# A change to a kernel

A Trainium2 kernel in raw Bass. Each change is traced through the code before it is run; then its result is given, and at the end why.

## The inputs

From the reference program:

~~~python
D_MODEL = 1024
BATCH = 1
SEQ = 256
DEPTH = 2
HEAD_DIM = 64
H_GDN = (3 * D_MODEL) // (8 * HEAD_DIM)
H_MOBA = D_MODEL // (4 * HEAD_DIM)
H_MLSTM = D_MODEL // HEAD_DIM - H_GDN - H_MOBA
W_GDN = H_GDN * HEAD_DIM
W_MOBA = H_MOBA * HEAD_DIM
W_MLSTM = H_MLSTM * HEAD_DIM
MIX_WIDTH = W_GDN + W_MOBA + W_MLSTM
CONV_WIDTH = 4
GDN_CHUNK = 64
MLSTM_CHUNK = 64
MOBA_BLOCK = 256
MOBA_TOPK = 3
MOBA_Q_BLOCK = 128
D_FF = 2816
N_SUB = 3
ALPHA = (2 * DEPTH) ** 0.25
BETA_INIT = (8 * DEPTH) ** -0.25
ADA_INIT = 0.1
LN_EPS = 1e-5
NORM_EPS = 1e-6
IN_SIZES = [3 * W_GDN, H_GDN, H_GDN, W_GDN,
            3 * W_MOBA,
            2 * W_MLSTM, W_MLSTM, H_MLSTM, H_MLSTM, W_MLSTM]
IN_SPLITS = [int(s) for s in np.cumsum(IN_SIZES)[:-1]]
D_IN = int(sum(IN_SIZES))
GRID_W = 64
CTX_LEN = 256
N_MIXERS = 4
Q_BLOCK = 128
ROPE_BASE = 10000.0
EPS = 1e-6
F32 = jnp.float32
MLA_HEADS = 16
MLA_Q_RANK = 384
MLA_KV_RANK = 256
MLA_NOPE = 64
MLA_ROPE = 32
MLA_V = 64
GLA_HEADS = 4
def setup_inputs(seed=0):
    out = dict(first_inputs(seed))
    for name, value in second_inputs(seed + 1).items():
        if name != "x":
            out[name + "_2"] = value
    return out
def setup_inputs(seed=0):
    import zlib
    import numpy as np
    out = dict(_drawn_inputs(seed))
    spreads = {}
    factors = {'ada_b': 3.015,
     'gdn_norm': 8.0,
     'mlstm_i_bias': 8.0,
     'mlstm_norm': 7.971,
     'ada_b_2': 2.808,
     'norm_g_2': 2.798,
     'mla_q_norm_2': 8.0,
     'mla_w_uq_2': 3.043,
     'mla_kv_norm_2': 8.0,
     'gla_b_gf_2': 7.374,
     'gla_b_gb_2': 8.0,
     'gla_o_norm_2': 5.885}
    for name, (base, spread) in spreads.items():
        noise = np.random.default_rng([zlib.crc32(name.encode()), seed]).standard_normal(out[name].shape)
        drawn = base * np.exp(spread * noise) if base else spread * noise
        out[name] = __import__('jax').numpy.asarray(drawn.astype(out[name].dtype))
    for name, factor in factors.items():
        out[name] = (out[name] * factor).astype(out[name].dtype)
    return out
~~~

## The kernel

This version passes the check below. Parts that the changes do not touch are left out, as marked.

~~~python
from contextlib import ExitStack
import numpy as np
import concourse.bass as bass
from concourse import mybir
ALU = mybir.AluOpType
ACT = mybir.ActivationFunctionType
AX = mybir.AxisListType
F32 = mybir.dt.float32
F32R = mybir.dt.float32r
P = 128
T = 256
D = 1024
KT = D // P
# ... lines 14 to 17 left out
LN_EPS, EPS = 1e-5, 1e-6
# ... lines 19 to 38 left out
FFN_ORDER = [c for p in range(FT // 2 + 1) for c in
             ((("w13", 2 * p), ("w13", 2 * p + 1)) if p < FT // 2 else ()) + ((("w2", p - 1),) if p else ())]
# ... lines 41 to 54 left out
for _name, _n in [("ident", 128), ("ones", 256), ("onehot", 64), ("blk", 128), ("pairs64", 6 * 64), ("halves", 448),
# ... lines 56 to 61 left out
QKV, MQK, VT, ROWS, COLT, SCR, NEW = 0, 3840, 4864, 6144, 7424, 7680, 18944
class Steps:
    def __init__(self, semaphore, found):
        self.semaphore, self.found, self.count = semaphore, found, 0
    def named(self, *key):
        self.count += 1
        if key:
            assert key not in self.found, key
            self.found[key] = (self.semaphore.name, self.count)
def build(nc, stream, cols_in, tab_in, wg_in, xt_in, ct_in, out, marks):
    found, order = {}, []
    with ExitStack() as ctx:
        def sb(name, shape, dtype=F32):
            return ctx.enter_context(nc.sbuf_tensor(name, shape, dtype))
# ... lines 76 to 80 left out
        ring = sb("ring", [P, RING, CHUNK])
        assert nc.sbuf_base == ring_at + 4 * RING * CHUNK
        res = sb("res", [P, KT, 2 * T])
        xa_at = next_at()
        xa = sb("xa", [P, KT, 2 * T])
        assert nc.sbuf_base == xa_at + 4 * KT * 2 * T
        tab = sb("tab", [P, NTAB])
        cols = sb("cols", [P, NCOLS])
        wk_at = next_at()
        wk = sb("wk", [P, WK])
        assert nc.sbuf_base == wk_at + 4 * WK
        sc = sb("sc", [P, 24])
        mod = sb("mod", [P, 2, 48])
# ... lines 94 to 99 stand in the diff
        xhi = nc.alloc_sbuf_tensor_at("xhi", [P, KT, T], F32R, offset=wk_at + 4 * NEW)
        xlo = nc.alloc_sbuf_tensor_at("xlo", [P, KT, T], F32R, offset=wk_at + 4 * (NEW + KT * T))
        hhi = nc.alloc_sbuf_tensor_at("hhi", [P, 4, T], F32R, offset=wk_at + 4 * (SCR + 8960))
        hlo = nc.alloc_sbuf_tensor_at("hlo", [P, 4, T], F32R, offset=wk_at + 4 * (SCR + 8960 + 4 * T))
        o_hi = nc.alloc_sbuf_tensor_at("o_hi", [P, 6, 2 * T], F32R, offset=wk_at + 4 * 20480)
        o_hi2 = nc.alloc_sbuf_tensor_at("o_hi2", [P, 2, 2 * T], F32R, offset=wk_at + 4 * 10240)
        PS = ctx.enter_context(nc.psum_tensor("ps", [P, 8, 512], F32))
        tensor_done, scalar_done = sem("tensor_done"), sem("scalar_done")
        vector_done, gpsimd_done = sem("vector_done"), sem("gpsimd_done")
        signals = {"tensor_done": tensor_done, "scalar_done": scalar_done, "vector_done": vector_done, "gpsimd_done": gpsimd_done}
        params_in, ones_in, tables_in = sem("params_in"), sem("ones_in"), sem("tables_in")
        tokens_in = sem("tokens_in")
# ... lines 112 to 114 left out
        def step(*key):
            return marks[key][1] if marks else 1
# ... lines 117 to 122 left out
        def bank(b, lo=0, hi=512):
            return PS[:, b, lo:hi]
# ... lines 125 to 134 left out
        def tiles(ap, n):
            return ap.rearrange("p (t n) -> p t n", n=n)
        def over(ap, k):
            return ap.unsqueeze(1).to_broadcast([ap.shape[0], k, ap.shape[1]])
# ... lines 139 to 142 left out
        ones = table("ones", 0, 128)
        blk = table("blk")
        XS = slice(T, 2 * T)
        CS = slice(0, T)
        ff_ax, ff_res, ff_cen, ff_sq = [W(SCR + 2048 * i, 2048) for i in range(4)]
# ... lines 148 to 157 left out
        zg, og = res[:, 0:3, CS], res[:, 3:6, CS]
# ... lines 159 to 186 left out
        sq2, xn2 = W(0, 4096), W(4096, 4096)
# ... lines 188 to 194 left out
        rs2 = W(16896, 1024)
        sq_c, sq_x = tiles(W(0, 2048), 256), tiles(W(2048, 2048), 256)
# ... lines 197 to 220 left out
            return 7 if li % 2 == 0 else 6
        GATE, SPLIT_MODS = 8, (0, 2, 5)
        MIXER_ADA = {0: 0, 1: 1, 3: 2, 4: 3, 6: 4, 8: 5, 10: 6, 11: 7}
        LATE_MODS = [(6, ch) for ch in range(GATE, 12)] + [(7, ch) for ch in range(GATE)]
# ... lines 225 to 231 stand in the diff
            return GATE + p // 2 if m in SPLIT_MODS and p % 2 and p < 8 else None
        def is_late(m, ch):
            return m in SPLIT_MODS and ch >= GATE
        def by_rows(m, ch):
            return m == 0 and ch < GATE
        def by_gpsimd(m, ch):
            return [0] if m in (2, 5) and ch < GATE else []
        def mod_acc(m, ch):
            if m == 7 or m == 6 and ch >= GATE:
# ... lines 241 to 246 left out
        def mod_before(m, ch):
            if is_late(m, ch):
                return (m, ch - 1) if ch > GATE else None
# ... lines 250 to 254 left out
            back = {6: 1}.get(m, 2)
            return (m, ch - back) if ch >= back else None
        def in_slot(m, ch):
            return m in (2, 5) and ch < GATE
        def hot_batch(m, ch):
            if by_rows(m, ch) or m in (2, 5) and ch < GATE:
# ... lines 261 to 266 left out
        def hot_place(m, ch, t, i):
            if is_late(m, ch):
                j = 2 * (ch - GATE) + t
# ... lines 270 to 272 left out
            return 2 * t + i, LATE_MODS.index((m, ch)) if (m, ch) in LATE_MODS else ch % GATE
# ... lines 274 to 283 left out
        def _(eng):
# ... lines 285 to 287 left out
            def mm(o, l, r, start, stop, free=False):
                last[0] = nc.tensor.matmul(o, l, r, start=start, stop=stop, skip_group_check=free)
# ... lines 290 to 317 left out
            def mod_cols(m, ch):
# ... lines 319 to 322 left out
                if batch is None and ch == 0 and m:
                    eng.wait_ge(vector_done, step("mod", m - 1))
                elif batch is not None and not quarters:
                    eng.wait_ge(vector_done, step("mod", batch[1]))
                for t in range(2):
                    for i in range(n):
                        data = mod_sum(m, ch, i)[:, P * t:P * t + P]
                        if batch is None:
                            mm(bank(7, 2 * ch + t, 2 * ch + t + 1), data, ones[:, 0:1], True, True)
                        else:
                            g, r = hot_place(m, ch, t, i)
                            mm(PS[32 * g:32 * g + 32, 7, 0:P], table("onehot", 31 - r, 32), data, g not in quarters, True, free=True)
# ... lines 335 to 339 left out
            def mod_turn(name, o, start=True):
                eng.wait_ge(vector_done, step("modrows", *name))
                mm(o, mod_rows[:, :], ident, start, True, free=True)
                last[0].then_inc(tensor_done, 1)
                done.named("modturn", *name)
            def ffn(l, f):
# ... lines 346 to 352 left out
                for p in range(12):
                    if p < FT // 2:
                        for j in (2 * p, 2 * p + 1):
                            hi, lo = take_halves("w13", l, f, j)
# ... lines 357 to 359 left out
                            if j == 0:
                                for k in range(KT):
                                    eng.wait_ge(scalar_done, step("xh", m, k))
                                    for half in range(2):
                                        mm(bank(b, 256 * half, 256 * half + 256), hi[:, k, P * half:P * half + P], xhi[:, k, :], k == 0 and half == 0, False, free=True)
                                for k in range(KT):
                                    for half in range(2):
                                        mm(bank(b, 256 * half, 256 * half + 256), lo[:, k, P * half:P * half + P], xhi[:, k, :], False, False, free=True)
                                for k in range(KT):
                                    eng.wait_ge(vector_done, step("xl", m, k))
                                    for half in range(2):
                                        mm(bank(b, 256 * half, 256 * half + 256), hi[:, k, P * half:P * half + P], xlo[:, k, :], False, k == KT - 1, free=True)
                            else:
                                for half in range(2):
                                    o, at = bank(b, 256 * half, 256 * half + 256), slice(P * half, P * half + P)
# ... lines 375 to 383 left out
                    if p >= 1:
                        hi, lo = take_halves("w2", l, f, p - 1)
                        def down(i, t):
# ... lines 387 to 389 left out
                            mm(o, hi[:, k, at], hhi[:, j % 4, :], j == 0 and t % 2 == 0, False, free=True)
                            mm(o, lo[:, k, at], hhi[:, j % 4, :], False, False, free=True)
                            mm(o, hi[:, k, at], hlo[:, j % 4, :], False, j == FT - 1, free=True)
# ... lines 393 to 397 left out
                        else:
                            for t in range(KT):
                                for i in range(2):
                                    if t == 0:
                                        eng.wait_ge(vector_done, step("h", m, 2 * p - 2 + i))
                                    down(i, t)
# ... lines 404 to 409 stand in the diff
                        found["down", m, j] = found["down", m, j - 1] = found["chunk", held[0]]
                    for ch in ada_of(m, p):
                        leave("ada", m + 1, ch)
                    if p and late_ada(m, p - 1):
                        mod_cols(m, late_ada(m, p - 1))
                    if m in SPLIT_MODS and p == 9:
                        mod_turn(("gates", m), bank(7, P, 2 * P), False)
                    if m in SPLIT_MODS and p == 10:
# ... lines 418 to 441 stand in the diff
                m = 3 * l + 1
                at = {"n": 0, "slot": 0}
                def head(ap, h, c=None):
                    a = ap[64 * (h % 2):64 * (h % 2) + 64, h // 2, :]
                    return a if c is None else a[:, P * c:P * c + P]
                def half(o, h):
# ... lines 448 to 462 left out
                def part(name):
# ... lines 464 to 470 left out
                    elif s - 2 in MOD_AT and MOD_AT[s - 2] == GATE - 1:
                        eng.wait_ge(vector_done, step("mod", m + 1))
# ... lines 473 to 502 left out
                    elif kind == "mo":
                        eng.wait_ge(*step_of("fread", m, 5))
                        for h in (2 * int(what), 2 * int(what) + 1):
                            o = half(beside(s, 256), h)
                            eng.wait_ge(scalar_done, step("mpt", m, h))
                            mm(o, vt[:, 0, 64 * h:64 * h + 64], m_pt[:, h, 0:256], True, False, free=True)
                            mm(o[:, P:T], vt[:, 1, 64 * h:64 * h + 64], m_pt[:, h, 256:384], False, True, free=True)
                    elif kind == "lm":
                        p = int(what)
                        for h in (2 * p, 2 * p + 1):
                            mm(half(beside(s, 256), h), each(ident[:, ROW_I + h:ROW_I + h + 1], 64)[:, 0, :], r_nm, True, True, free=True)
# ... lines 514 to 659 left out
                def tt(h, c):
                    return g_tt[:, P * (2 * h + c):P * (2 * h + c) + P]
# ... lines 662 to 742 left out
            def mla():
# ... lines 744 to 821 left out
                def turned(h):
                    eng.wait_ge(vector_done, step("pn", h))
                    if h == 0:
                        eng.wait_ge(vector_done, step("mod", 7))
# ... lines 826 to 857 left out
                for t in range(KT):
                    eng.wait_ge(vector_done, step("res", 5, t))
# ... lines 860 to 1230 left out
        def _(eng):
            eng.dma_start(cols[:, :], cols_in).then_inc(params_in, 16)
            eng.dma_start(tab[:, 0:HEAD], tab_in[:, 0:HEAD]).then_inc(ones_in, 16)
            mid = found["chunk_no", "w13", 1, 1, 4][1]
            wg_after = found["chunk_no", "gla_in", 0][1]
            rows = 0
            for n, tag in enumerate(order):
# ... lines 1238 to 1243 left out
                if n == GATE:
                    eng.dma_start(res[:, :, XS], xt_in.rearrange("(k p) t -> p k t", p=P)).then_inc(tokens_in, 16)
                if n == GATE + 5:
# ... lines 1247 to 1250 left out
                if n == mid:
                    eng.wait_ge(vector_done, step("oa_done", 4))
                    eng.wait_ge(vector_done, step("lh", 4, 2))
                    eng.dma_start(res[:, :, CS], ct_in.rearrange("(k p) t -> p k t", p=P)).then_inc(tokens_in, 16)
            for half in range(2):
                eng.wait_ge(vector_done, step("final", half))
                eng.dma_start(out.rearrange("(k p) t -> p k t", p=P)[:, 4 * half:4 * half + 4], tiles(ff_cen, 256)[:, 4 * half:4 * half + 4]).then_inc(out_stored, 16)
            eng.wait_ge(out_stored, 32)
        @block.scalar
        def _(eng):
            done = Steps(scalar_done, found)
            def act(o, i, f, *key, **kw):
                done.named(*key)
                return nc.scalar.activation(o, i, f, **kw)
            def one_table():
                nc.scalar.preload_act_table_set("natural_log_exp_and_others")
            def log_mean(o, sums, n, eps, *key):
                act(o, sums, ACT.Ln, *key, scale=1.0 / n, bias=col("eps", 0 if eps == LN_EPS else 1)).then_inc(scalar_done, 1)
            def root(ap, *key):
                eng.wait_ge(scalar_done, done.count)
                act(ap, ap, ACT.Exp, *key, scale=-0.5).then_inc(scalar_done, 1)
# ... lines 1272 to 1277 left out
            def whole(m, c):
# ... lines 1279 to 1281 left out
                elif m:
                    eng.wait_ge(tensor_done, step("acc", m - 1))
# ... lines 1284 to 1290 left out
            def modulate():
                m, x = 0, aux[:, 0, :]
                whole(m, 0)
                eng.wait_ge(tokens_in, 16)
                eng.wait_ge(vector_done, step("aux", m))
                highs(m, res[:, :, XS], x[:, 0:8], mod[:, 0, 0:8], range(KT))
# ... lines 1297 to 1299 left out
            def context(half):
                x = tiles(aux[:, 0, 0:32], 2)
                md = tiles(mod[:, 0, :], 2)
                eng.wait_ge(vector_done, step("aux", 6))
                for t in range(4 * half, 4 * half + 4):
                    eng.wait_ge(vector_done, step("xnc", half))
                    act(xa[:, t, CS], tiles(xn2, 512)[:, t, CS], ACT.Identity, "xc6", t, scale=x[:, t, 1:2], bias=md[:, t, 1:2]).then_inc(scalar_done, 1)
# ... lines 1307 to 1319 stand in the diff
                    one_table()
                for q in range(4):
                    eng.wait_ge(vector_done, step("cen", m, q))
                    act(ff_sq[:, 512 * q:512 * q + 512], ff_cen[:, 512 * q:512 * q + 512], ACT.Square, "sq", m, q).then_inc(scalar_done, 1)
                if m == 5:
                    context(0)
                eng.wait_ge(tensor_done, step("var", m))
                log_mean(ff_rstd, bank(5, 0, 256), D, LN_EPS, "ve", m)
                root(ff_rstd, "rstd", m)
# ... lines 1329 to 1332 left out
                if to_ffn:
                    for q in range(4):
                        eng.wait_ge(vector_done, step("xn", m, q))
                        highs(m + 1, tiles(ff_cen, 256), co[:, 16:24], co[:, 24:32], range(2 * q, 2 * q + 2))
                    for c in range(1, 4):
                        whole(m + 1, c)
                else:
                    for q in range(2):
                        eng.wait_ge(vector_done, step("xn", m, q))
                        affine(m, xa[:, :, XS], tiles(ff_cen, 256), co[:, 16:24], co[:, 24:32], range(2 * q, 2 * q + 2), ("xm_a0", "xm_a")[q], m + 1)
                g0_, b0_ = COLS["ln_g"][0] + 8 * m, COLS["ln_b"][0] + 8 * m
                affine(m, res[:, :, XS], tiles(ff_cen, 256), cols[:, g0_:g0_ + 8], cols[:, b0_:b0_ + 8], range(0, 4))
                eng.wait_ge(vector_done, step("xn", m, 3))
                affine(m, res[:, :, XS], tiles(ff_cen, 256), cols[:, g0_:g0_ + 8], cols[:, b0_:b0_ + 8], range(4, 8), "normed", m)
            def ffn(l, f):
# ... lines 1348 to 1351 left out
                act(tiles(ff_ax, 256), res[:, :, XS], ACT.Copy, "ax", m, scale=ALPHA).then_inc(scalar_done, 1)
                for c, (kind, j) in enumerate(FFN_ORDER):
                    if kind == "w13":
                        eng.wait_ge(tensor_done, step("ab", m, j))
                        if j >= 2:
                            eng.wait_ge(vector_done, step("hf", m, j - 2))
# ... lines 1358 to 1363 stand in the diff
                at = {"n": 0}
                def gate_or_copy(t, src, *key):
                    if t < 12:
                        act(zg[:, t - 9], src, ACT.Silu, *key).then_inc(scalar_done, 1)
                    elif t < 16:
# ... lines 1369 to 1375 left out
                def part(s):
# ... lines 1377 to 1406 left out
                    elif kind == "mo":
                        p = int(what)
                        eng.wait_ge(tensor_done, step("beside", m, s))
                        act(xa[:, 3 + p, CS], beside(s, 256), ACT.Copy, *key).then_inc(scalar_done, 1)
# ... lines 1411 to 1438 left out
                act(g_sq, W(QKV, 1536), ACT.Square, "l2sq", m).then_inc(scalar_done, 1)
# ... lines 1440 to 1478 left out
                act(o_sq, banks(4, 768), ACT.Square, "oa_sq", m).then_inc(scalar_done, 1)
# ... lines 1480 to 1486 left out
                act(l_sq, l_h, ACT.Square, "lsq", m).then_inc(scalar_done, 1)
# ... lines 1488 to 1491 left out
                act(tiles(ff_ax, 256), res[:, :, XS], ACT.Copy, "ax", m, scale=ALPHA).then_inc(scalar_done, 1)
                norm(m)
            def mla():
# ... lines 1495 to 1499 left out
                act(sq_x[:, 0:4], res[:, 0:4, XS], ACT.Square, "sqx", 0).then_inc(scalar_done, 1)
# ... lines 1501 to 1539 left out
                for n in range(5):
                    eng.wait_ge(tensor_done, step("in2", m, n))
                    act(cq[:, n], bank(n % 6), ACT.Copy, "in2_copy", m, n).then_inc(scalar_done, 1)
                    act(tiles(cq_sq, 512)[:, n], bank(n % 6), ACT.Square, "cqsq", n).then_inc(scalar_done, 1)
                    found["in2_read", m, n] = found["cqsq", n]
                eng.wait_ge(vector_done, step("kr"))
                act(k_h[64:96, :, :], over(k_rot[64:96, :], 8), ACT.Copy, "k_rope").then_inc(scalar_done, 1)
# ... lines 1547 to 1575 left out
            def gla():
                m = 7
                for t in range(KT):
                    eng.wait_ge(vector_done, step("res2", 6, t))
                    act(tiles(sq2, 512)[:, t], res[:, t, :], ACT.Square, "sq7", t).then_inc(scalar_done, 1)
# ... lines 1581 to 1587 left out
                for t in range(KT):
                    eng.wait_ge(vector_done, step("xn7", t))
                    act(xa[:, t, CS], tiles(xn2, 512)[:, t, CS], ACT.Identity, "xc", t, scale=x[:, t, 1:2], bias=md[:, t, 1:2]).then_inc(scalar_done, 1)
# ... lines 1591 to 1673 left out
                for half in range(2):
                    hs = slice(4 * half, 4 * half + 4)
                    act(whi_xa[:, hs, CS], xa[:, hs, XS], ACT.Copy, "gxh", half).then_inc(scalar_done, 1)
# ... lines 1677 to 1692 left out
                act(a_sq, banks(0, 2048), ACT.Square, "aosq").then_inc(scalar_done, 1)
# ... lines 1694 to 1709 left out
                for ch in range(4):
                    eng.wait_ge(vector_done, step("fres", ch))
                    act(ff_sq[:, 512 * ch:512 * ch + 512], ff_res[:, 512 * ch:512 * ch + 512], ACT.Square, "fsq", ch).then_inc(scalar_done, 1)
# ... lines 1713 to 1730 left out
        def _(eng):
# ... lines 1732 to 1736 left out
            def tt(o, a, b, op, *key):
                return do(v.tensor_tensor(o, a, b, op), *key)
# ... lines 1739 to 1744 left out
            MUL, ADD, SUB = ALU.mult, ALU.add, ALU.subtract
            def mod_part(m, ch):
# ... lines 1747 to 1751 left out
                acc = mod_acc(m, ch)
# ... lines 1753 to 1757 left out
                for k in range(KT):
                    for i in vecs:
# ... lines 1760 to 1763 left out
                        else:
                            eng.wait_ge(vector_done, done.count + 1 - 2 * len(vecs))
                            stt(a, w[:, k, :], c, a, MUL, ADD, *(("modacc", m, ch) if k == KT - 1 and i == vecs[-1] else ())).then_inc(vector_done, 1)
                found["chunk", n] = found["modacc", m, ch]
                pair = acc.rearrange("p (v e) n -> p v e n", e=2)
                eng.wait_ge(vector_done, done.count)
                tt(pair[:, :, 0, :], pair[:, :, 0, :], pair[:, :, 1, :], ADD, "modsum", m, ch).then_inc(vector_done, 1)
            def rows_out(name, final):
                eng.wait_ge(tensor_done, step("modcol", *final))
                copy(mod_rows[:, :], bank(7, 0, P), "modrows", *name).then_inc(vector_done, 1)
            def gate(m):
                eng.wait_ge(tensor_done, step("modturn", "gates", m))
                eng.wait_ge(vector_done, done.count)
                tt(tiles(mod[:, m % 2, 16:24], 4), turned_out(bank(7, P, 2 * P))[:, 8:10], tiles(col("ada_b", 24 * m + 16, 8), 4), ADD, "gate", m).then_inc(vector_done, 1)
                eng.wait_ge(vector_done, done.count)
                ts(aux[:, m % 2, 8:16], mod[:, m % 2, 16:24], 1.0, ADD, 0.5, MUL).then_inc(vector_done, 1)
# ... lines 1780 to 1783 left out
            def late_gate(m):
                eng.wait_ge(tensor_done, step("modturn", *(("mod", 7) if m == 6 else ("gates", 7))))
                eng.wait_ge(vector_done, done.count)
                tt(*both_vectors(mod[:, m % 2, 32:48], 0, col("ada_b2", 24 * (m - 6) + 16, 8)), ADD, "gate", m).then_inc(vector_done, 1)
            def modulation(m):
                if m in SPLIT_MODS:
                    eng.wait_ge(tensor_done, step("modcol", m, GATE - 1))
                else:
                    eng.wait_ge(tensor_done, step("modturn", "mod", m))
                if m >= 2:
                    eng.wait_ge(scalar_done, step("xm_a", m - 2))
                o = mod[:, m % 2, :]
                x = aux[:, m % 2, :]
                if m in SPLIT_MODS:
                    eng.wait_ge(vector_done, done.count)
                    tt(o[:, 0:16], bank(7, 0, 16), col("ada_b", 24 * m, 16), ADD, "mod", m).then_inc(vector_done, 1)
                    eng.wait_ge(vector_done, done.count)
                    ts(x[:, 0:8], o[:, 8:16], 1.0, ADD, None, None, "aux", m).then_inc(vector_done, 1)
                elif m < 6:
                    eng.wait_ge(vector_done, done.count)
                    tt(tiles(o[:, 0:24], 4), turned_out(bank(7, 0, P))[:, 0:6], tiles(col("ada_b", 24 * m, 24), 4), ADD, "mod", m).then_inc(vector_done, 1)
                    eng.wait_ge(vector_done, done.count)
                    ts(x[:, 0:8], o[:, 8:16], 1.0, ADD).then_inc(vector_done, 1)
                    if m % 3 == 1:
                        eng.wait_ge(vector_done, done.count)
                        ts(x[:, 8:16], o[:, 16:24], 1.0, ADD, None, None, "aux", m).then_inc(vector_done, 1)
                    else:
                        eng.wait_ge(vector_done, done.count)
                        ts(x[:, 8:16], o[:, 16:24], 1.0, ADD, 0.5, MUL, "aux", m).then_inc(vector_done, 1)
                else:
                    eng.wait_ge(vector_done, done.count)
                    tt(*both_vectors(o[:, 0:32], 0 if m == 6 else 4, col("ada_b2", 24 * (m - 6), 16)), ADD, "mod", m).then_inc(vector_done, 1)
                    eng.wait_ge(vector_done, done.count)
                    ts(x[:, 0:16], o[:, 16:32], 1.0, ADD).then_inc(vector_done, 1)
                    eng.wait_ge(vector_done, done.count)
                    tt(tiles(x[:, 0:16], 2), tiles(x[:, 0:16], 2), each(col("norm_g", 8 * (m - 6), 8), 2), MUL, "aux", m).then_inc(vector_done, 1)
            def affine(o, i, scale, bias, kts, *key):
                eng.wait_ge(vector_done, done.count)
                for t in kts:
                    ts(o[:, t], i[:, t], scale[:, t:t + 1], MUL, bias[:, t:t + 1], ADD, *(key if t == kts[-1] else ())).then_inc(vector_done, 1)
# ... lines 1824 to 1835 left out
            def modulate():
                m, x = 0, aux[:, 0, :]
                affine(xa[:, :, XS], res[:, :, XS], x[:, 0:8], mod[:, 0, 0:8], range(KT), "xm_d", m)
                low_tokens(m)
                lows(m, 1)
                lows(m, 2)
# ... lines 1842 to 1850 stand in the diff
                for t in range(KT):
# ... lines 1852 to 1867 stand in the diff
                    co = aux[:, (m + 1) % 2, :]
                    eng.wait_ge(vector_done, done.count)
                    tt(co[:, 16:24], col("ln_g", 8 * m, 8), co[:, 0:8], MUL).then_inc(vector_done, 1)
                    tt(co[:, 24:32], col("ln_b", 8 * m, 8), co[:, 0:8], MUL).then_inc(vector_done, 1)
                    eng.wait_ge(vector_done, done.count)
                    tt(co[:, 24:32], co[:, 24:32], mod[:, (m + 1) % 2, 0:8], ADD).then_inc(vector_done, 1)
# ... lines 1874 to 1879 left out
                for q in range(4):
                    hs = slice(2 * q, 2 * q + 2)
                    tt(cen[:, hs], cen[:, hs], over(ff_rstd, 2), MUL, "xn", m, q).then_inc(vector_done, 1)
# ... lines 1883 to 1889 left out
                else:
                    affine(res[:, :, XS], cen, col("ln_g", 40, 8), col("ln_b", 40, 8), range(4, 8))
                    eng.wait_ge(vector_done, done.count)
                    tt(sq_x[:, 4:8], res[:, 4:8, XS], res[:, 4:8, XS], MUL, "sqx", 1).then_inc(vector_done, 1)
                eng.wait_ge(scalar_done, step("normed", m))
            def ffn(l, f):
# ... lines 1896 to 1898 left out
                for c, (kind, j) in enumerate(FFN_ORDER):
                    if kind == "w13":
# ... lines 1901 to 1908 left out
                        tt(hlo[:, j % 4, :], ff_h, hhi[:, j % 4, :].bitcast(F32), SUB, "h", m, j).then_inc(vector_done, 1)
                    if c + 3 < len(FFN_ORDER):
                        lows(m, c + 3)
                    if kind == "w13" and j == 18 and m in SPLIT_MODS:
# ... lines 1913 to 1918 stand in the diff
                    elif kind == "w13" and late_ada(m, j // 2):
                        mod_part(m, late_ada(m, j // 2))
                norm(m)
            def mixer(l):
                m = 3 * l + 1
                at = {"n": 0}
                def conv(t, src, *key):
# ... lines 1926 to 1930 left out
                    for back in (1, 2):
                        eng.wait_ge(vector_done, done.count)
                        stt(y[:, back:], src[:, :T - back], cw(3 - back), y[:, back:], MUL, ADD).then_inc(vector_done, 1)
                    eng.wait_ge(vector_done, done.count)
                    stt(y[:, 3:], src[:, :T - 3], cw(0), y[:, 3:], MUL, ADD, "conv", m, t).then_inc(vector_done, 1)
# ... lines 1936 to 1944 left out
                def part(s):
# ... lines 1946 to 1954 left out
                    elif kind == "ms":
                        h = int(what)
                        eng.wait_ge(tensor_done, step("beside", m, s))
                        stt(m_s[:, h], beside(s), QS, table("neg_q", 0, 384), MUL, ADD, *key).then_inc(vector_done, 1)
# ... lines 1959 to 1997 left out
                def rows():
                    eng.wait_ge(scalar_done, step("rln", m))
                    eng.wait_ge(vector_done, done.count)
                    stt(r_ln, r_u, 0.0, r_ln, ALU.max, ADD).then_inc(vector_done, 1)
# ... lines 2002 to 2006 left out
                    do(v.tensor_tensor_scan(r_cs[:, 0:P], onesrow[:, 0:P], r_ln[:, 0:P], 0.0, MUL, ADD)).then_inc(vector_done, 1)
# ... lines 2008 to 2010 left out
                    do(v.tensor_tensor_scan(r_cs[:, P:T], onesrow[:, 0:P], r_ln[:, P:T], rkeep, MUL, ADD)).then_inc(vector_done, 1)
# ... lines 2012 to 2024 left out
                    ts(r_beta[B, :], r_beta[B, :], 1.0, ADD).then_inc(vector_done, 1)
# ... lines 2026 to 2029 left out
                for i, ch in enumerate(WIN_FIRST):
# ... lines 2031 to 2033 left out
                    if ch == 12:
                        ts(r_u, bank(1, 256, 512), col("row_bias", l), ADD, col("row_sign"), MUL, "proj_read", m, i).then_inc(vector_done, 1)
# ... lines 2036 to 2056 left out
                tt(tiles(g_dt, 128), tiles(banks(1, 1536), 128), over(table("neg_t", 0, 128), 12), ADD, "gb_read", m).then_inc(vector_done, 1)
# ... lines 2058 to 2065 left out
                for b in range(2):
                    hs = slice(64 * b, 64 * b + 64)
                    tt(tiles(g_ap, 64)[hs], kk[hs, :, hs], dt[hs, :, hs], MUL).then_inc(vector_done, 1)
                tt(tiles(g_a21, 64), kk[0:64, :, 64:P], dt[0:64, :, 64:P], MUL, "a21", m).then_inc(vector_done, 1)
                for g in range(2):
                    sl = slice(384 * g, 384 * g + 384)
                    eng.wait_ge(vector_done, done.count)
                    tt(tiles(g_tp[:, sl], 64), tiles(g_ap[:, sl], 64), over(table("halves", 0, 64), 6), MUL).then_inc(vector_done, 1)
                    eng.wait_ge(vector_done, done.count)
                    tt(tiles(g_tp[:, sl], 64), over(table("halves", 384, 64), 6), tiles(g_tp[:, sl], 64), SUB, "t0", m, g).then_inc(vector_done, 1)
# ... lines 2076 to 2079 left out
                for li in range(1, 6):
                    mask = table("halves", 64 * li, 64)
                    for g in range(2):
# ... lines 2083 to 2085 left out
                        tt(tiles(g_x[:, sl], 64), tiles(bank(1 + g, 0, 384), 64), over(mask, 6), MUL, "xs", m, li, g).then_inc(vector_done, 1)
# ... lines 2087 to 2120 left out
                stt(xa[:, 0:3, CS], tiles(o_rstd, 256), col("gdn_norm", l), zg, MUL, MUL, "oa_done", m).then_inc(vector_done, 1)
# ... lines 2122 to 2124 left out
                stt(l_h, banks(6, 768), -1.0 / HD, l_h, MUL, ADD, "lcen", m).then_inc(vector_done, 1)
# ... lines 2126 to 2130 left out
            def mla():
# ... lines 2132 to 2134 left out
                eng.wait_ge(scalar_done, step("rs2", m))
                for t in range(KT):
                    tt(x3[:, t, XS], res[:, t, XS], rs2[:, 256:512], MUL, "xn6", t).then_inc(vector_done, 1)
# ... lines 2138 to 2144 left out
                tt(k_rot[64:96, :], k_rot[64:96, :], q_rot[64:96, :], ADD, "kr").then_inc(vector_done, 1)
# ... lines 2146 to 2149 left out
                for t in range(5):
                    g = col("q_norm", t) if t < 3 else col("kv_norm", t - 3)
                    stt(cq[:, t], cq[:, t], g, rs2[:, 0:512] if t < 3 else rs2[:, 512:1024], MUL, MUL, *(("cqn", m) if t == 4 else ())).then_inc(vector_done, 1)
                for c in range(8, 12):
                    mod_part(*LATE_MODS[c])
                def q_part(h):
# ... lines 2156 to 2164 left out
                    tt(q[64:96, :], q[64:96, :], q_rot[64:96, :], ADD, "q_read", h).then_inc(vector_done, 1)
# ... lines 2166 to 2230 left out
            def gla():
                m = 7
                eng.wait_ge(scalar_done, step("rs2", m))
# ... lines 2234 to 2238 left out
                for t in range(KT + 1):
                    if t < KT:
                        tt(x3[:, t], res[:, t, :], rs2[:, 0:512], MUL, "xn7", t).then_inc(vector_done, 1)
                    if t:
                        eng.wait_ge(vector_done, step("xn7", t - 1))
                        ts(xa[:, t - 1, XS], x3[:, t - 1, XS], x[:, t - 1, 0:1], MUL, md[:, t - 1, 0:1], ADD, "xd", t - 1).then_inc(vector_done, 1)
# ... lines 2245 to 2252 left out
                def sums(d, s):
                    for h in range(4):
                        do(v.tensor_tensor_scan(a_b[d][s][:, h], ones1, a_u[d][:, 512 * h + 256 * s:512 * h + 256 * s + 256], 0.0, MUL, ADD)).then_inc(vector_done, 1)
# ... lines 2256 to 2285 left out
                def gather(li):
# ... lines 2287 to 2289 left out
                    if li < 0:
                        stt(tiles(a_c, 64), tiles(b, 64), 2.0, over(table("halves", 384, 64), 8), MUL, MUL, "lev_read", li).then_inc(vector_done, 1)
                    elif li < 6:
                        tt(tiles(a_cm, 64), tiles(b, 64), over(table("pairs64", 64 * li, 64), 8), MUL, "lev_read", li).then_inc(vector_done, 1)
                        eng.wait_ge(vector_done, done.count)
                        if li < 5:
                            tt(a_c, a_c, a_cm, ADD).then_inc(vector_done, 1)
                        else:
                            for half in range(2):
                                u = slice(64 * half, 64 * half + 64)
                                tt(a_at[u, :, u], tiles(a_c, 64)[u], tiles(a_cm, 64)[u], ADD).then_inc(vector_done, 1)
# ... lines 2301 to 2329 left out
                for half in range(2):
                    hs = slice(4 * half, 4 * half + 4)
                    eng.wait_ge(scalar_done, step("gxh", half))
                    tt(whi_xa[:, hs, XS], xa[:, hs, XS], whi_xa[:, hs, CS].bitcast(F32), SUB, "gxl", half).then_inc(vector_done, 1)
# ... lines 2334 to 2338 left out
                for h in range(6):
                    if h < 4:
                        tt(o4[:, h], tiles(banks(0, 2048)[:, 512 * h:512 * h + 512], 256), over(tiles(a_rs, 256)[:, h], 2), MUL, "aon", h).then_inc(vector_done, 1)
# ... lines 2342 to 2352 left out
                for ch in range(4):
                    eng.wait_ge(tensor_done, step("y2", m, ch))
                    for t in (2 * ch, 2 * ch + 1):
                        stt(tiles(ff_res, 256)[:, t], bank(4 + ch, 256 * (t % 2), 256 * (t % 2) + 256), mod[:, 1, 32 + 2 * t:33 + 2 * t],
                            res[:, t, XS], MUL, ADD, *(("fres", ch) if t % 2 else ())).then_inc(vector_done, 1)
# ... lines 2358 to 2371 left out
            eng.wait_ge(tokens_in, 16)
# ... lines 2373 to 2379 left out
        def _(eng):
            done = Steps(gpsimd_done, found)
            def mod_chunk(m, ch):
# ... lines 2383 to 2391 left out
                for half in (1024, 512, 256):
                    eng.wait_ge(gpsimd_done, done.count)
                    nc.gpsimd.tensor_tensor(prod[:, 0:half], prod[:, 0:half], prod[:, half:2 * half], ALU.add).then_inc(gpsimd_done, 1)
# ... lines 2395 to 2411 left out
    both = [first[:, li] + first[:, li].T for li in range(6)]
# ... lines 2413 to 2470 left out
    kind = tag[0]
# ... lines 2472 to 2545 left out
~~~

## The check

Each version is built for the chip and then run in the instruction-level simulator with its race detector on. The run must end, and the outputs must be finite and agree with the reference within bounds. A version can fail by a data race, a semaphore race, a deadlock, NaN or inf, wrong values, a read of memory that it has not written, or a refusal by the build. The simulator fills memory that was never written with NaN and refuses most reads of bytes that still belong to an earlier tile.

## Change 1, to the kernel above

~~~diff
--- before.py
+++ after.py
@@ -94,6 +94,7 @@
         aux = sb("aux", [P, 2, 32])
         small = sb("small", [P, 48])
         mod_rows = sb("mod_rows", [P, 128])
+        rs_c = sb("rs_c", [P, 256])
         low = nc.alloc_sbuf_tensor_at("low", [P, RING, CHUNK], F32R, offset=ring_at)
         whi_wk = nc.alloc_sbuf_tensor_at("whi_wk", [P, HALVES - 1, CHUNK], F32R, offset=wk_at)
         whi_xa = nc.alloc_sbuf_tensor_at("whi_xa", [P, KT, 2 * T], F32R, offset=xa_at)
@@ -225,7 +226,7 @@
         def ada_of(m, p):
             if m == 5:
                 return (p - 2,) if 2 <= p < GATE + 2 else ()
-            return {8: (8, 9), 9: (10,), 10: (11,), 11: ()}.get(p, (p,))
+            return {8: (8, 9), 9: (10, 11), 10: (), 11: ()}.get(p, (p,))
         def beside(s, n=384):
             return bank(0, 0, n) if s % 2 == 0 else bank(7, 128, 128 + n)
         def late_ada(m, p):
@@ -404,6 +405,8 @@
                                 if t % 2 and t < KT - 1:
                                     last[0].then_inc(tensor_done, 1)
                                     done.named("accb", m, t // 2)
+                                if t == 4:
+                                    mod_turn(("mod", m + 1), bank(7, 0, P))
                         j = 2 * p - 1
                         release()
                         c += 1
@@ -418,24 +421,28 @@
                         eng.wait_ge(vector_done, step("gate", m))
                     for ch in (ada_of(m, p - 1) if p else ()):
                         mod_cols(m + 1, ch)
+                    if m == 5 and p == 10:
+                        eng.wait_ge(vector_done, step("sqcf"))
+                        for t in range(2):
+                            mm(bank(7, 256, 512), ones, tiles(ff_cen, 256)[:, t], False, t == 1, free=True)
+                        last[0].then_inc(tensor_done, 1)
+                        done.named("ms2c")
                 found["acc", m] = found["accb", m, 3] = found["down", m, FT - 1]
             def norm_sums(m):
-                if m == 5:
-                    eng.wait_ge(scalar_done, step("sqc"))
-                    for t in range(KT):
-                        mm(bank(6, 0, 256), ones, sq_c[:, t], t == 0, t == KT - 1)
-                    last[0].then_inc(tensor_done, 1)
-                    done.named("ms2c")
-                for t in range(KT):
+                eng.wait_ge(vector_done, step("fold", m))
+                for t in range(2):
+                    mm(bank(4, 0, 256), ones, tiles(ff_sq, 256)[:, t], t == 0, False)
+                for t in range(6, KT):
                     eng.wait_ge(vector_done, step("res", m, t))
-                    mm(bank(4, 0, 256), ones, tiles(ff_res, 256)[:, t], t == 0, t == KT - 1)
+                    mm(bank(4, 0, 256), ones, tiles(ff_res, 256)[:, t], False, t == KT - 1)
                 last[0].then_inc(tensor_done, 1)
                 done.named("mu", m)
-                if m % 3 != 1:
-                    mod_turn(("mod", m + 1), bank(7, 0, P))
-                for t in range(KT):
+                for t in range(4):
                     eng.wait_ge(scalar_done, step("sq", m, t // 2))
-                    mm(bank(5, 0, 256), ones, tiles(ff_sq, 256)[:, t], t == 0, t == KT - 1)
+                    mm(bank(5, 0, 256), ones, tiles(ff_sq, 256)[:, t], t == 0, False)
+                for q in range(2, 4):
+                    eng.wait_ge(vector_done, step("sqfold", m, q))
+                    mm(bank(5, 0, 256), ones, tiles(ff_sq, 256)[:, 2 * q], False, q == 3)
                 last[0].then_inc(tensor_done, 1)
                 done.named("var", m)
             def mixer(l):
@@ -1307,13 +1314,11 @@
             def norm(m):
                 to_ffn = m < 5 and m % 3
                 if m == 5:
-                    eng.wait_ge(tokens_in, 32)
-                    eng.wait_ge(tensor_done, step("acc", m))
-                    act(sq_c, res[:, :, CS], ACT.Square, "sqc").then_inc(scalar_done, 1)
                     one_table()
                     eng.wait_ge(tensor_done, step("ms2c"))
-                    log_mean(rs2[:, 0:256], bank(6, 0, 256), D, EPS)
-                    root(rs2[:, 0:256], "rsc")
+                    eng.wait_ge(vector_done, step("mod", 6))
+                    log_mean(rs_c[:, :], bank(7, 256, 512), D, EPS)
+                    root(rs_c[:, :], "rsc")
                 if to_ffn:
                     whole(m + 1, 0)
                 if m < 5:
@@ -1358,6 +1363,9 @@
                         act(ff_sil[j % 2], bank(4 + j % 3, 0, 256), ACT.Silu, "sil", m, j).then_inc(scalar_done, 1)
                     if c + HALVES < len(FFN_ORDER):
                         whole(m, c + HALVES)
+                    if m == 5 and kind == "w13" and j == 15:
+                        eng.wait_ge(tokens_in, 32)
+                        act(tiles(ff_cen, 256), res[:, :, CS], ACT.Square, "sqc").then_inc(scalar_done, 1)
                 norm(m)
             def mixer(l):
                 m = 3 * l + 1
@@ -1842,9 +1850,11 @@
             def context(half):
                 hs = slice(4 * half, 4 * half + 4)
                 eng.wait_ge(scalar_done, step("rsc"))
-                tt(tiles(xn2, 512)[:, hs, CS], res[:, hs, CS], over(rs2[:, 0:256], 4), MUL, "xnc", half).then_inc(vector_done, 1)
+                tt(tiles(xn2, 512)[:, hs, CS], res[:, hs, CS], over(rs_c[:, :], 4), MUL, "xnc", half).then_inc(vector_done, 1)
             def norm(m):
                 g = aux[:, m % 2, 8:16]
+                if m % 3 != 1:
+                    rows_out(("mod", m + 1), (m + 1, GATE - 1 if m == 5 else 11))
                 eng.wait_ge(tensor_done, step("accb", m, 0))
                 eng.wait_ge(scalar_done, step("ax", m))
                 eng.wait_ge(vector_done, done.count)
@@ -1852,16 +1862,23 @@
                     eng.wait_ge(tensor_done, step("accb", m, t // 2))
                     stt(tiles(ff_res, 256)[:, t], bank(t // 2, 256 * (t % 2), 256 * (t % 2) + 256), g[:, t:t + 1],
                         tiles(ff_ax, 256)[:, t], MUL, ADD, "res", m, t).then_inc(vector_done, 1)
+                    if t == 3:
+                        eng.wait_ge(vector_done, done.count)
+                        tt(ff_sq[:, 0:512], ff_res[:, 0:512], ff_res[:, 512:1024], ADD).then_inc(vector_done, 1)
+                    if t == 5:
+                        eng.wait_ge(vector_done, done.count)
+                        tt(ff_sq[:, 0:512], ff_sq[:, 0:512], ff_res[:, 1024:1536], ADD, "fold", m).then_inc(vector_done, 1)
                 if m % 3 != 1:
-                    rows_out(("mod", m + 1), (m + 1, GATE - 1 if m == 5 else 11))
+                    modulation(m + 1)
                 eng.wait_ge(tensor_done, step("mu", m))
                 eng.wait_ge(vector_done, done.count)
                 cen = tiles(ff_cen, 256)
                 for q in range(4):
                     hs = slice(2 * q, 2 * q + 2)
                     stt(cen[:, hs], over(bank(4, 0, 256), 2), -1.0 / D, tiles(ff_res, 256)[:, hs], MUL, ADD, "cen", m, q).then_inc(vector_done, 1)
-                if m % 3 != 1:
-                    modulation(m + 1)
+                for q in range(2, 4):
+                    eng.wait_ge(scalar_done, step("sq", m, q))
+                    tt(ff_sq[:, 512 * q:512 * q + 256], ff_sq[:, 512 * q:512 * q + 256], ff_sq[:, 512 * q + 256:512 * q + 512], ADD, "sqfold", m, q).then_inc(vector_done, 1)
                 if m == 5:
                     context(0)
                 if m < 5:
@@ -1913,6 +1930,11 @@
                         rows_out(("gates", m), (m, 11))
                     if kind == "w13" and j == 20 and m in SPLIT_MODS:
                         gate(m)
+                    if m == 5 and kind == "w13" and j == 18:
+                        eng.wait_ge(scalar_done, step("sqc"))
+                        tt(ff_cen[:, 0:1024], ff_cen[:, 0:1024], ff_cen[:, 1024:2048], ADD).then_inc(vector_done, 1)
+                        eng.wait_ge(vector_done, done.count)
+                        tt(ff_cen[:, 0:512], ff_cen[:, 0:512], ff_cen[:, 512:1024], ADD, "sqcf").then_inc(vector_done, 1)
                     if kind == "w13" and j % 2:
                         for ch in ada_of(m, j // 2):
                             mod_part(m + 1, ch)
~~~

### Trace

1. The hunks, in order.
 - `rs_c`: a new SBUF tile [128, 256], 1 KiB per partition.
 - `ada_of`: for m other than 5, chunk 11 moves from p=10 to p=9.
 - PE down loop: `mod_turn(("mod", m + 1), bank(7, 0, P))` now follows t == 4.
 - PE p=10, m=5: two matmuls of `ones` with `ff_cen` into bank 7 columns 256:512, signalled as `ms2c`. `norm_sums` now uses folded sums in banks 4 and 5.
 - Scalar `norm(5)`: Ln reads bank 7 columns 256:512 into `rs_c`, after `ms2c` and `mod 6`.
 - Scalar FFN j=15, m=5: squares `res[:, :, CS]` into `ff_cen`.
 - Vector: `context` reads `rs_c`; `rows_out` moves to the head of `norm`; folds go into `ff_sq`; `modulation` comes earlier; `sqfold` is added.
 - Vector FFN j=18, m=5: folds `ff_cen` to 512 columns, signalled as `sqcf`.

2. Arithmetic of the mean fold. `ff_res[:, 0:512]` holds t=0,1 and 512:1024 holds t=2,3; 1024:1536 adds t=4,5. PE takes the two folded tiles and then t=6,7, so all eight are counted once. The first matmul has start at t == 0 and the stop is at t == 7. The first add waits `done.count` after t=3, and the second waits after t=5, which covers the first add. `fold` is the last signal, so PE reads finished data.

3. Does the fold in `ff_sq[:, 0:512]` collide with the Scalar squares that later overwrite it? Square q=0 waits `cen m 0`; `cen` waits `mu`; `mu` is signalled by the last matmul, after the fold tiles have been read. It closes at `eng.wait_ge(tensor_done, step("mu", m))`.

4. Variance. Tiles 0 to 3 are taken as squares q=0,1. For q=2, `ff_sq[:, 1024:1280]` gains 1280:1536, which is tile 4 += tile 5; for q=3, tile 6 += tile 7. PE reads tiles 4 and 6 after `sqfold`. Each fold waits the matching square. All eight tiles enter once.

5. Context sum of squares. At j=15 Scalar writes eight 256-column tiles into `ff_cen`. Could Vector or Scalar still be reading the former `ff_cen` to make xhi and xlo? PE waited `xh` and `xl` for every k at j=0, and Scalar waits `ab m 15`, which comes later in PE order, so those reads are over. `tokens_in` ≥ 32 covers both token loads of 16 each. Vector waits `sqc`, adds 0:1024 and 1024:2048, waits, and adds 0:512 and 512:1024. Two tiles remain, and PE sums both. The new `cen` writes in `norm(5)` wait `mu`, later on PE than `ms2c`. This place is ordered.

6. Accumulate bits for `ms2c`. Both matmuls have start False, so t=0 must find clear bits in bank 7 columns 256:512. By the Trainium skill's PSUM page, a first matmul clears the whole bank on the quadrants it writes. The mod matmuls use start `g not in quarters` on 32-partition quadrants of bank 7, columns 0:128. The gates turn at p=9 also relies on columns left clear over all 128 partitions, and it sets only columns 128:256. The maps that pick the quadrants are left out, but the same clearing that serves the gates turn serves 256:512. The later `mod_turn` with start True clears bits and leaves the finished sums' data alone.

7. Deadlock over the moved `mod_turn`. For m=0, 2, 3, `ada_of(m, 9)` gives 10 and 11; `mod_cols(m + 1, 11)` runs at the end of p=10. Vector's `rows_out` waits that, before its `accb` waits. PE at p=11, t=4 waits `modrows`, which needs only p=10 work. For m=5 the final chunk is 7: `ada_of(5, 9)` is (7,), so `mod_cols(6, 7)` also runs at p=10. Vector reaches `norm` after `h 21`, which needs only `ab 21`. There is no cycle. The branch that encloses t == 4 is partly left out, but it carries the `accb` signals of the last round.

8. Scalar in `norm(5)`: Ln waits `ms2c` and `mod 6`. Vector gives `mod 6` before it waits `mu`, and does not need `rsc` until `context(0)`; Scalar issues its squares before its own `context(0)`, so `sqfold` can finish. No cycle here. The Ln read is kept after Vector's bank 7 reads in `modulation`, and after PE's turn.

9. Bank 7 around `ms2c`, engine by engine. PE at the end of p=10 for m=5 runs:
 - `eng.wait_ge(vector_done, step("gate", m))`,
 - `mod_cols(6, 7)`, whose completion is `modcol 6 7`,
 - `eng.wait_ge(vector_done, step("sqcf"))`,
 - two matmuls into `bank(7, 256, 512)`, all 128 partitions.

 The Vector side opens `norm(5)` with `rows_out(("mod", 6), (6, 7))`: `eng.wait_ge(tensor_done, step("modcol", *final))`, then `copy(mod_rows[:, :], bank(7, 0, P), ...)`.

10. Can that copy run while the `ms2c` matmuls write bank 7? The copy waits only `modcol 6 7`, the signal just before `ms2c`. PE's only new wait at p=10 is `sqcf`, given by Vector at j=18, before `rows_out` in Vector order. So neither orders copy against matmul: `modrows` is awaited by PE only at p=11, t=4, after `ms2c`, and Vector does not wait `ms2c`.

11. Timing makes this likely. FFN order at the end is w13 20, w13 21, w2 9, w2 10. Vector's last printed FFN work is `h 21`; `lows(m, c + 3)` ends at c=29 of 33, and `ada_of(5, 10)` is (). While PE runs w2 9 and `mod_cols(6, 7)`, Vector can finish `h 21` and stand at `modcol 6 7`. When that fires, the copy reads columns 0:128 of bank 7 as PE, with `sqcf` long satisfied, writes columns 256:512. The bytes are disjoint, but the quadrants are the same.

12. Does disjointness save it? The Trainium skill's PSUM page says a TensorE write and a VectorE read of one bank and quadrant at the same time collide even at disjoint columns, and that guarding must be by bank and quadrant, not by address. The kernel's other bank 7 uses follow this: PE waits `gate` before `mod_cols`, although gate reads columns 128:256 and the hot matmuls write 0:128. Before the change, `ms2c` wrote bank 6, so `rows_out` had no such neighbour.

13. Remaining: `rs_c` is written by Ln and Exp and read after `rsc`. `rs_c` adds 1 KiB; the total cannot be formed from the printed lines. The operands are fp32 SBUF or a single PSUM input, which their engines allow.

14. Weighing: sums, bits and waits hold elsewhere. The one unordered pair is `rows_out`'s copy of bank 7 against the `ms2c` matmuls, a PSUM bank conflict likely on the natural schedule. A data race is the forecast; the doubt is whether an unseen line orders the two.

Verdict before the run: it fails with a data race (chance of passing: 21 in 100).

### Result

The version failed with a data race.

~~~text
PsumBankConflict: PSUM bank conflict (core 0): DVE READ(ps) and the earlier PE WRITE(ps) both use PSUM bank 7, partitions 0-31, and nothing orders them: the earlier instruction is PE instruction #8414 and engine DVE is only synchronized with PE instructions through #8412.
Prior Instruction I-9435 :  PE Matmult out=[dt.float32@ps_set+3840:[[4096, 128], [1, 256]]] in=[dt.float32@wk_set+12032:[[23552, 128], [1, 256]], dt.float32@tab_set+128:[[3328, 128], [1, 128]]] start_tensor_calc=False stop_tensor_calc=True tile_size=(128, 128) tile_position=(0, 0)  update:S[tensor_done]++1
Current Instruction I-17271 : DVE TensorCopy wait:S[tensor_done]>=440 out=[dt.float32@mod_rows_set:[[128, 128], [1, 128]]] in=[dt.float32@ps_set+3584:[[4096, 128], [1, 128]]]  update:S[vector_done]++1
  Fi
~~~

## Trying a fix

Step 10 found it. PE WRITE #8414 is the second `ms2c` matmul: `ps` offset 3840 is bank 7, column 256, reading `ff_cen` at `wk` 12032. The DVE TensorCopy of `rows_out` reads from 3584, column 0, after `tensor_done` ≥ 440, the `modcol` count, which covers PE only through #8412. The repair makes it await `ms2c`.

~~~diff
--- before.py
+++ after.py
@@ -1855,4 +1855,6 @@
                 g = aux[:, m % 2, 8:16]
                 if m % 3 != 1:
+                    if m == 5:
+                        eng.wait_ge(tensor_done, step("ms2c"))
                     rows_out(("mod", m + 1), (m + 1, GATE - 1 if m == 5 else 11))
                 eng.wait_ge(tensor_done, step("accb", m, 0))
~~~

The `ms2c` increment sits on the last of the two matmuls, so the copy follows both. PE needs only `sqcf` and `gate` for them, both given earlier by Vector, so no cycle arises. The next printed bank 7 write, the turn at p=11, waits `modrows`. No count or space changes. The remaining doubt is what the stopped run hid: the accumulate bits of columns 256:512, the Ln read of bank 7, and the context path in `norm(5)`. Chance of passing: 85 in 100.

The patched version passed the check.

The pass confirms that waiting for `ms2c` ends the conflict, and brings no deadlock or wrong values in the simulator; the patched version was not run on a chip. It cures the fault and keeps the whole change. The copy and Vector's later norm work now stand behind `ms2c`. "PE needs only `sqcf` and `gate`" is false: PE also passes, among others, the `h` waits of `w2` 9, which Vector gives earlier too. Part of `mod_cols`, which PE runs just before `ms2c`, is left out, so for the waits there the absence of a cycle rests on the run.

## Why change 1 failed

The deciding rule is that two engines' accesses to one PSUM bank and the same partitions must be ordered, even at disjoint columns. It is the check's, and the Trainium skill's PSUM page agrees. On a chip, an overlap of the two would raise `PSUM_COLLISION`, status 1004, and the read would mostly return wrong data (not run). Before the change, `ms2c` wrote bank 6.

The trace in hindsight. Steps 9 to 12 decided it: they name the exact pair.

One false step, 7: "needs only `ab 21`". In Vector's order, `h 21` also stands behind `eng.wait_ge(scalar_done, step("sqc"))` at j=18 and, at j=20, `gate(m)`, which waits for the `modturn` of the gates. The conclusion of no cycle survives, since that turn is issued at p=9 and Scalar gives `sqc` at j=15.

The result settles the closing doubt: no unseen line orders the pair. Step 6 rested on left-out quadrant maps; the patched version keeps the same start False matmuls in bank 7, and its correct values support that step in the simulator only.

To carry over. When a matmul moves into a PSUM bank that another engine reads on the same partitions, check that the two are ordered, even if the columns are disjoint. For instance, the reader waits for the signal of that matmul or of a later one, or the matmul waits until the read is done. A PE signal just before the matmul does not cover it.
